# A change to a kernel

A Trainium2 kernel in raw Bass. Each change is traced through the code before it is run; then its result is given, and at the end why.

## The inputs

From the reference program:

~~~python
D_MODEL = 1024
BATCH = 1
SEQ = 512
DEPTH = 1
D_A = D_MODEL
CONV_A_WIDTH = 3
D_R = (D_MODEL * 5) // 4
N_RG_BLOCKS = 10
RG_BLOCK = D_R // N_RG_BLOCKS
CONV_R_WIDTH = 4
RG_C = 8.0
SPLITS = (D_A, 2 * D_A, 3 * D_A, 3 * D_A + D_R, 3 * D_A + 2 * D_R, 3 * D_A + 2 * D_R + D_MODEL)
D_IN = 3 * D_A + 2 * D_R + 2 * D_MODEL
N_EXPERTS = 16
N_GROUPS = 4
EXPERTS_PER_GROUP = N_EXPERTS // N_GROUPS
TOP_K = 2
D_FF_EXPERT = D_MODEL // 2
DN_ALPHA = (2.0 * DEPTH) ** 0.25
DN_BETA = (8.0 * DEPTH) ** -0.25
LN_EPS = 1e-5
kernel_name = 'hybrid_conv_rglru_grouped_moe_deepnorm'
_drawn_inputs = setup_inputs
def setup_inputs(seed: int = 0) -> dict:
    key = jax.random.key(seed)
    ks = jax.random.split(key, 24)
    def nrm(k, shape, scale):
        return jax.random.normal(k, shape, jnp.float32) * scale
    u = jax.random.uniform(ks[10], (DEPTH, D_R), jnp.float32, minval=0.9, maxval=0.999)
    p = u ** (1.0 / RG_C)
    rg_lambda = jnp.log(p) - jnp.log1p(-p)
    return {
        'x': nrm(ks[0], (BATCH, SEQ, D_MODEL), 1.0),
        'w_in': nrm(ks[1], (DEPTH, D_MODEL, D_IN), D_MODEL ** -0.5),
        'conv_a_w': nrm(ks[2], (DEPTH, CONV_A_WIDTH, D_A), CONV_A_WIDTH ** -0.5),
        'w_branch_a': nrm(ks[3], (DEPTH, D_A, D_MODEL), DN_BETA * D_A ** -0.5),
        'conv_r_w': nrm(ks[4], (DEPTH, CONV_R_WIDTH, D_R), CONV_R_WIDTH ** -0.5),
        'conv_r_b': nrm(ks[5], (DEPTH, D_R), 0.01),
        'w_rg_a': nrm(ks[6], (DEPTH, N_RG_BLOCKS, RG_BLOCK, RG_BLOCK), RG_BLOCK ** -0.5),
        'b_rg_a': nrm(ks[7], (DEPTH, N_RG_BLOCKS, RG_BLOCK), 0.01),
        'w_rg_x': nrm(ks[8], (DEPTH, N_RG_BLOCKS, RG_BLOCK, RG_BLOCK), RG_BLOCK ** -0.5),
        'b_rg_x': nrm(ks[9], (DEPTH, N_RG_BLOCKS, RG_BLOCK), 0.01),
        'rg_lambda': rg_lambda,
        'w_branch_r': nrm(ks[11], (DEPTH, D_R, D_MODEL), DN_BETA * D_R ** -0.5),
        'w_out': nrm(ks[12], (DEPTH, D_MODEL, D_MODEL), DN_BETA * D_MODEL ** -0.5),
        'ln1_g': 1.0 + nrm(ks[13], (DEPTH, D_MODEL), 0.02),
        'ln1_b': nrm(ks[14], (DEPTH, D_MODEL), 0.02),
        'w_router': nrm(ks[15], (D_MODEL, N_EXPERTS), D_MODEL ** -0.5),
        'b_router': nrm(ks[16], (N_EXPERTS,), 0.01),
        'w_exp_gate': nrm(ks[17], (DEPTH, N_EXPERTS, D_MODEL, D_FF_EXPERT), D_MODEL ** -0.5),
        'w_exp_up': nrm(ks[18], (DEPTH, N_EXPERTS, D_MODEL, D_FF_EXPERT), D_MODEL ** -0.5),
        'w_exp_down': nrm(ks[19], (DEPTH, N_EXPERTS, D_FF_EXPERT, D_MODEL), DN_BETA * D_FF_EXPERT ** -0.5),
        'ln2_g': 1.0 + nrm(ks[20], (DEPTH, D_MODEL), 0.02),
        'ln2_b': nrm(ks[21], (DEPTH, D_MODEL), 0.02),
    }
def setup_inputs(seed=0):
    import zlib
    import numpy as np
    out = dict(_drawn_inputs(seed))
    spreads = {}
    factors = {'b_rg_a': 84.043, 'b_rg_x': 32.393, 'ln2_g': 25.722, 'ln2_b': 23.947, 'conv_r_b': 2.717}
    for name, (base, spread) in spreads.items():
        noise = np.random.default_rng([zlib.crc32(name.encode()), seed]).standard_normal(out[name].shape)
        drawn = base * np.exp(spread * noise) if base else spread * noise
        out[name] = __import__('jax').numpy.asarray(drawn.astype(out[name].dtype))
    for name, factor in factors.items():
        out[name] = (out[name] * factor).astype(out[name].dtype)
    return out
~~~

## The kernel

This version passes the check below. Parts that the changes do not touch are left out, as marked.

~~~python
from contextlib import ExitStack
import concourse.bass as bass
from concourse import mybir
P = 128
F32 = mybir.dt.float32
F32R = mybir.dt.float32r
BF16 = mybir.dt.bfloat16
I32 = mybir.dt.int32
U32 = mybir.dt.uint32
ACT = mybir.ActivationFunctionType
ALU = mybir.AluOpType
AX = mybir.AxisListType.X
# ... lines 13 to 19 left out
        self.eng, self.sem, self.n = eng, sem, 0
    def link(self, ins):
        ins.then_inc(self.sem, 1)
        self.n = self.n + 1
        self.eng.wait_ge(self.sem, self.n)
# ... lines 25 to 30 left out
def trunk_moe(nc, x, w_in, conv_a_w, w_branch_a, conv_r_w, conv_r_b, w_rg_a, b_rg_a, w_rg_x, b_rg_x,
              rg_lambda, w_branch_r, w_out, ln1_g, ln1_b, w_router, b_router,
              w_exp_gate, w_exp_up, w_exp_down, ln2_g, ln2_b, out):
    _, S, D = x.shape
    DR = conv_r_b.shape[1]
    NE, DF = w_exp_gate.shape[1], w_exp_gate.shape[3]
    GRP = 4
    NG = NE // GRP
    KD, KR, KF = D // P, DR // P, DF // P
    TT = S // P
    ALPHA = 2.0 ** 0.25
    BLOCKS = NE + (2 * S - 1) // (P + 1)
    ROWS = 2 * S
# ... lines 44 to 59 left out
    out2 = out.rearrange("a s d -> (a s) d")
# ... lines 61 to 65 left out
    ys = nc.dram_tensor("ys", (ROWS + P, D), F32, kind="Internal").ap()
    tab = nc.dram_tensor("tab", (BLOCKS * P, 3), I32, kind="Internal").ap()
    with ExitStack() as ctx:
        base = (nc.sbuf_base + 31) // 32 * 32
        def at(name, kib, shape, dt=F32):
            return nc.alloc_sbuf_tensor_at(name, shape, dt, offset=base + int(kib * KIB))
        def sem(name):
            return ctx.enter_context(nc.semaphore(name))
# ... lines 74 to 100 left out
        x1 = at("x1", 186, [P, TT, D])
        ident = at("ident", 202, [P, P])
        before = at("before", 202.5, [P, P])
# ... lines 104 to 113 left out
        slots = at("slots", 206.25, [P, P], BF16)
        pick = at("pick", 206.5, [P, 2, TT, 3], I32)
        lists = at("lists", 206.625, [P, BLOCKS, 3], I32)
# ... lines 117 to 120 left out
        keys = at("keys", 205.3125, [P, 3, TT])
# ... lines 122 to 137 left out
        o_hi = [at(f"o_hi{h}", o, [P, KD, S], F32R) for h, o in enumerate([76, 106])]
        o_lo = [at(f"o_lo{h}", o, [P, KD, S], F32R) for h, o in enumerate([0, 122])]
        st1 = at("st1", 207, [P, TT, 20])
        est = [at(f"est{s}", o, [P, 4, DF]) for s, o in enumerate([16, 24, 32, 40, 106, 114])]
        ehi = [at(f"ehi{s}", o, [P, 4, DF], F32R) for s, o in enumerate([48, 64, 76, 0, 122, 170])]
        elo = [at(f"elo{s}", o, [P, 4, DF], F32R) for s, o in enumerate([56, 96, 84, 8, 130, 178])]
        xe = [at("xe0", 138, [P, D]), at("xe1", 92, [P, D])]
# ... lines 145 to 147 left out
        xe1_lo = at("xe1_lo", 166, [P, KD, P], F32R)
        sg = at("sg", 150, [P, DF])
        hb = at("hb", 152, [P, DF])
        hT_hi = at("hT_hi", 154, [P, KF, P], F32R)
        hT_lo = at("hT_lo", 156, [P, KF, P], F32R)
        yb = [at("yb0", 158, [P, D]), at("yb1", 72, [P, D])]
# ... lines 154 to 163 stand in the diff
        ps6 = [psC[0][:, 0, :], psC[0][:, 1, :], psC[1][:, 0, :], psC[1][:, 1, :], psB[0], psB[1]]
        logit_ps = [psB[0][:, t * NE:(t + 1) * NE] for t in range(TT - 1)] + [psB[1][:, 0:NE]]
        pick_ps = [None, psC[1][:, 0, :], psC[1][:, 1, :]]
        out_ps = [pairs[3], pairs[0], pairs[1], pairs[2]]
        x_landed = [sem(f"x_landed{t}") for t in range(TT)]
        sp_step = sem("sp_step")
# ... lines 170 to 250 left out
        e_landed = [sem(f"e_landed{s}") for s in range(6)]
        gu_hi = sem("gu_hi")
        gu_lo = sem("gu_lo")
        gu_used = sem("gu_used")
        d_hi = sem("d_hi")
        d_lo = sem("d_lo")
        d_used = sem("d_used")
# ... lines 258 to 267 left out
        h_t = sem("h_t")
        h_h = sem("h_h")
        h_l = sem("h_l")
        y_evac = sem("y_evac")
        y_stored = [sem(f"y_stored{p}") for p in range(2)]
        more_stored = sem("more_stored")
        ys_zeroed = sem("ys_zeroed")
# ... lines 275 to 280 stand in the diff
        out_ready = sem("out_ready")
        stored = sem("stored")
        C_CA = lambda k, j: k * KD + j
        C_CR = lambda k, j: 3 * KD + k * KR + j
        C_CB = 3 * KD + 4 * KR
        C_BA, C_BX, C_LAM = C_CB + KR, C_CB + 2 * KR, C_CB + 3 * KR
# ... lines 287 to 290 left out
        def load_expert(sp, b, s, expert=None, again=False):
            if again or b > 0:
                if s < 4:
                    sp.wait_ge(gu_lo, b * 4 + (s - 3))
                else:
                    sp.wait_ge(d_lo, b * 2 + (s - 5))
            if expert is not None:
                sp.wait_ge(gu_lo, 4 * NE)
# ... lines 299 to 308 left out
            sp.dma_start(est[s][:], src).then_inc(e_landed[s], 16)
        @block.sync
        def _(sp):
            def load_x(t):
                sp.dma_start(x1[:, t, :], x2[t * P:(t + 1) * P, :]).then_inc(x_landed[t], 16)
# ... lines 314 to 318 left out
            def part(view, c0, j):
# ... lines 320 to 382 left out
            for q, v in enumerate((ln1_g, ln1_b)):
                sp.dma_start(ln1_gb[q][:], v.to_broadcast([P, D])).then_inc(ln1_landed, 16)
# ... lines 385 to 389 left out
            for t in range(TT - 1):
                sp.wait_ge(x1_done, t + 1)
                sp.dma_start(x1d[t * P:(t + 1) * P, :], x1[:, t, :]).then_inc(x1_stored, 16)
# ... lines 393 to 398 left out
            sp.dma_start(x1d[S - P:S, :], x1[:, TT - 1, :]).then_inc(x1_stored, 16)
            for s in range(4):
                load_expert(sp, 2, s)
            for s in range(4, 6):
                load_expert(sp, 1, s)
            with sp.Fori(3, NE) as b:
                for s in range(4):
                    load_expert(sp, b, s, again=True)
                for s in (4, 5):
# ... lines 408 to 432 stand in the diff
            nc.gpsimd.memset(ones[:], 1.0).then_inc(pool_step, 1)
            nc.gpsimd.memset(zero[:], 0.0).then_inc(pool_step, 1)
            nc.gpsimd.iota(iota_e[:], pattern=[[1, NE]], base=0, channel_multiplier=0,
                           allow_small_or_imprecise_dtypes=True).then_inc(pool_step, 1)
            nc.gpsimd.iota(slots[:], pattern=[[1, P]], base=0, channel_multiplier=0,
                           allow_small_or_imprecise_dtypes=True).then_inc(pool_step, 1)
            pool.wait_ge(pool_step, 4)
            nc.gpsimd.affine_select(out=ident[:], in_=ones[:], compare_op=ALU.is_equal, fill=0.0,
# ... lines 441 to 454 left out
            for q, row in enumerate((S, ROWS)):
# ... lines 456 to 462 left out
            for n in range(2 * TT):
                pool.wait_ge(tile_done, 21 + n)
                pool.dma_start(ys[n * P:(n + 1) * P, :], zero[:]).then_inc(ys_zeroed, 16)
            pool.wait_ge(tab_cleared, 16)
            pool.wait_ge(trash_zeroed, 16)
            pool.wait_ge(ys_zeroed, 16 * 2 * TT)
            def gather(b, idx):
                pool.indirect_dma_start(out=xe[b % 2][:], out_offset=None, in_=x1d,
                                        in_offset=bass.IndirectOffsetOnAxis(ap=idx, axis=0),
                                        bounds_check=S - 1, oob_is_err=False).then_inc(xe_landed[b % 2], 16)
            def scatter(b, idx):
# ... lines 474 to 480 stand in the diff
                gather(e, pick0[:, e:e + 1])
            pool.wait_ge(dest_done, 1)
            for n in range(2):
                for t in range(TT):
                    pool.indirect_dma_start(
                        out=tab, out_offset=bass.IndirectOffsetOnAxis(ap=dest[:, n, t:t + 1], axis=0),
                        in_=pick[:, n, t, :], in_offset=None).then_inc(scat, 16)
            pool.wait_ge(scat, 16 * 2 * TT)
            pool.dma_start(lists[:], tab.rearrange("(b p) w -> p b w", p=P)).then_inc(lists_landed, 16)
            pool.wait_ge(lists_landed, 16)
            for b in range(3, NE):
                pool.wait_ge(xe_t, b - 1)
# ... lines 493 to 500 stand in the diff
                with pool.Fori(0, more) as i:
                    pool.wait_ge(more_stored, i * 16 + 16)
                    pool.wait_ge(xe_t, i + NE)
                    pool.dma_start(cur[:], tab[ds(i * P + NE * P, P), :]).then_inc(cur_landed, 16)
                    pool.wait_ge(cur_landed, i * 16 + 16)
                    pool.sem_inc(pool_step, 1)
                    pool.indirect_dma_start(out=xe[0][:], out_offset=None, in_=x1d,
                                            in_offset=bass.IndirectOffsetOnAxis(ap=cur[:, 0:1].bitcast(U32), axis=0)
                                            ).then_inc(more_landed, 16)
                    pool.wait_ge(y_evac, i * 2 + (2 * NE + 2))
                    pool.sem_inc(pool_step, 1)
# ... lines 512 to 520 stand in the diff
                pe.wait_ge(x_landed[t], 16)
                if t >= 2:
                    pe.wait_ge(xt_lo, t - 1)
                for k in range(KD):
                    mm = pe.transpose(psC[t % 2][:, k // 4, (k % 4) * P:(k % 4 + 1) * P],
                                      x1[:, t, k * P:(k + 1) * P], ident[:])
                mm.then_inc(xt_t, 1)
            def early_warm(n):
                for _ in range(n):
                    pe.matmul(psB[1][:, 0:P], ones[:], ones[:], start=True, stop=True)
            def first_half(ks):
                m_hi, m_lo = (buf[:, :, 0:SH] for buf in (xT_hi, xT_lo))
                for k in ks:
                    pe.matmul(psA[0][:, 0:SH], whi[0][:, k, :], m_hi[:, k, :], start=(k == 0), stop=False)
                    pe.matmul(psA[0][:, 0:SH], whi[0][:, k, :], m_lo[:, k, :], start=False, stop=False)
                    pe.matmul(psA[0][:, 0:SH], wlo[0][:, k, :], m_hi[:, k, :], start=False, stop=(k == KD - 1))
# ... lines 537 to 550 left out
            pe.transpose(psB[0][:, 0:NROW], rows[0:NROW, :], ident[0:NROW, 0:NROW]).then_inc(chan_t, 1)
            def product(bank, stat, moving, K, ready=None):
                (s_hi, s_lo), (m_hi, m_lo) = stat, moving
                for k in range(K):
# ... lines 555 to 558 left out
                    mm = pe.matmul(bank, s_lo[:, k, :], m_hi[:, k, :], start=False, stop=(k == K - 1))
# ... lines 560 to 567 left out
            def rg(j, p, first=False):
# ... lines 569 to 572 left out
                for n in range(2):
                    pe.matmul(psB[n], rg_hi[p][:, n, :], xc_hi[:], start=True, stop=False)
                    pe.matmul(psB[n], rg_hi[p][:, n, :], xc_lo[:], start=False, stop=False)
                    mm = pe.matmul(psB[n], rg_lo[p][:, n, :], xc_hi[:], start=False, stop=True)
                mm.then_inc(rg_done, 1)
# ... lines 578 to 625 left out
            def out_tile(h, t, between={}):
# ... lines 627 to 629 left out
                for k in range(KD):
# ... lines 631 to 639 left out
                    mm = pe.matmul(out_ps[t][:, h, :], mg_hi[:, k, cols], o_lo[h][:, k, :], start=False,
                                   stop=(k == KD - 1))
                mm.then_inc(o_done, 1)
            def r_back(t, h):
                pe.wait_ge(r_done, h * TT + t + 1)
                for k in range(4 * h, 4 * h + 4):
                    mm = pe.transpose(out_ps[t][:, h, (k % 4) * P:(k % 4 + 1) * P],
# ... lines 647 to 654 left out
            def router_part(t, ks):
                for k in ks:
                    mm = pe.matmul(logit_ps[t], x1T[:, t, k, :], wr[:, k, :],
# ... lines 658 to 691 left out
            for q in range(TT):
                mm = pe.matmul(psB[1][:, TT * NE:(TT + 1) * NE], ones_b[:], sel[:, q, :],
                               start=(q == 0), stop=(q == TT - 1))
            mm.then_inc(pos_done, 1)
            def rows_t(b, p, landed, count):
                pe.wait_ge(landed, count)
                if not (isinstance(b, int) and b == 0):
                    pe.wait_ge(xe_l, b)
                for k in range(KD):
                    mm = pe.transpose(psC[0][:, k // 4, (k % 4) * P:(k % 4 + 1) * P],
                                      xe[p][:].rearrange("p (c k) -> p k c", k=KD)[:, k, :], ident[:])
                mm.then_inc(xe_t, 1)
            def gate_up(b, first=False, parts=range(4), rows=None):
                x_hi, x_lo = rows or (xe_hi, xe_lo)
                if not first:
                    pe.wait_ge(xe_l, b + 1)
                for s in parts:
                    if first and s < 2:
                        pe.wait_ge((x0_l, xe_l)[s], 1)
                    if s % 2 == 0 and not first:
                        pe.wait_ge((silu_done, h_done)[s // 2], b)
                    pe.wait_ge(gu_lo, b * 4 + (s + 1))
                    for k in range(4):
                        q = 4 * (s % 2) + k
                        pe.matmul(psA[s // 2], x_hi[:, q, :], ehi[s][:, k, :], start=(q == 0), stop=False)
                        pe.matmul(psA[s // 2], x_hi[:, q, :], elo[s][:, k, :], start=False, stop=False)
                        mm = pe.matmul(psA[s // 2], x_lo[:, q, :], ehi[s][:, k, :], start=False,
                                       stop=(q == KD - 1))
                    mm.then_inc(gu_used, 1)
            def hidden_t(b, first=False):
                pe.wait_ge(h_done, b + 1)
                if not first:
                    pe.wait_ge(h_l, b)
                for k in range(KF):
# ... lines 726 to 736 stand in the diff
                        for n in range(2):
                            at_k = 2 * q + n
                            pe.matmul(psB[n], hT_hi[:, k, :], ehi[4 + s][:, at_k, :], start=(k == 0), stop=False)
                            pe.matmul(psB[n], hT_hi[:, k, :], elo[4 + s][:, at_k, :], start=False, stop=False)
                            mm = pe.matmul(psB[n], hT_lo[:, k, :], ehi[4 + s][:, at_k, :], start=False,
                                           stop=(k == KF - 1))
                    mm.then_inc(d_used, 1)
            def picks(e):
                for q in range(TT):
                    mm = pe.matmul(pick_ps[e][:, 0:2], chosen_by[:, e - 1, q, :], tokid[:, q, :],
                                   start=(q == 0), stop=(q == TT - 1))
                mm.then_inc(pick_t, 1)
            warm(6, psB[0])
            pe.wait_ge(x1_done, TT - 1)
            pe.wait_ge(x1_half, 1)
            for k in range(KD):
                if k == 4:
                    pe.wait_ge(x1_done, TT)
                for t in range(TT):
                    if k == 0:
                        pe.wait_ge(first_done, t + 1)
                    mm = pe.matmul(psC[0][:, k // 4, (k % 4) * P:(k % 4 + 1) * P], x1[:, t, k * P:(k + 1) * P],
                                   first_by[:, t, :], start=(t == 0), stop=(t == TT - 1))
                if k == 3:
                    mm.then_inc(x0_t, 1)
                    pe.wait_ge(by_done, 1)
                    picks(1)
            mm.then_inc(xe_t, 1)
            gate_up(0, first=True, parts=range(1))
            pe.wait_ge(by_done, 2)
            picks(2)
            gate_up(0, first=True, parts=range(1, 2))
            rows_t(1, 1, xe_landed[1], 16)
            gate_up(0, first=True, parts=range(2, 4))
            gate_up(1, parts=range(2), rows=(xe1_hi, xe1_lo))
            hidden_t(0, first=True)
            gate_up(1, parts=range(2, 4), rows=(xe1_hi, xe1_lo))
            rows_t(2, 0, xe_landed[0], 16)
            down(0, first=True)
            hidden_t(1)
            def turn(b, p, landed, count):
                gate_up(b)
                rows_t(b + 1, p, landed, count)
                down(b - 1)
                hidden_t(b)
            with pe.Fori(1, NE // 2 - 1) as i:
# ... lines 783 to 815 stand in the diff
                mm.then_inc(sum_done, 1)
        @block.scalar
        def _(act):
            A = nc.scalar.activation
            def hi(N, p, K=KD, first=False):
                n, half = N
                act.wait_ge(w_landed[p], half * 16 + 16)
                if not first:
                    act.wait_ge(tile_done, n - 1)
                A(whi[p][:, 0:K, :], wst[p][:, 0:K, :], ACT.Copy).then_inc(w_hi, 1)
            for t in range(TT):
                act.wait_ge(xt_t, t + 1)
                A(xT_hi[:, :, t * P:(t + 1) * P], psC[t % 2][:].rearrange("p a (b c) -> p (a b) c", c=P),
                  ACT.Copy).then_inc(xt_hi, 1)
# ... lines 830 to 833 left out
            A(decay[:, 1, :], chan[:, C_LAM:C_LAM + KR], ACT.Abs).then_inc(decay_act, 1)
            act.wait_ge(decay_act, 1)
            A(decay[:, 2, :], decay[:, 1, :], ACT.Exp, scale=-1.0).then_inc(decay_act, 1)
            def conv_start(j, p, first=False):
# ... lines 838 to 840 left out
                A(xc[p][:], psA[p], ACT.Identity, bias=_col(chan, C_CB, j),
                  scale=_col(chan, C_CR(3, 0), j)).then_inc(xc_start, 1)
            def rg_round(j, p, first=False):
                j, half = j
                act.wait_ge(rg_landed[p], half * 32 + 32)
                if not first:
                    act.wait_ge(rg_done, j - 1)
                A(rg_hi[p][:], rg_st[p][:], ACT.Copy).then_inc(rgw_hi, 1)
            def xc_round(j, p, first=False):
# ... lines 850 to 852 left out
                A(xc_hi[:], xc[p][:], ACT.Copy).then_inc(xc_h, 1)
            def sigmoids(j, p, first=False):
# ... lines 855 to 858 left out
                A(ig[p][:], psB[1], ACT.Sigmoid, bias=_col(chan, C_BX, j)).then_inc(gate_done, 1)
# ... lines 860 to 880 left out
            with act.Fori(0, KD // 2) as i:
                for q in range(2):
                    j, m = 2 * i + q, 3 * q
                    N = lambda n: (6 * i + (N_A + m + n), 3 * i + (N_A + m + n) // 2)
                    act.wait_ge(tile_done, 6 * i + (N_A + m + 1))
                    act.wait_ge(v_done, j)
                    A(tmp[0][:], ps6[m], ACT.Copy).then_inc(c_read, 1)
# ... lines 888 to 891 left out
                    A(tmp[2][:], tmp[1][:], ACT.Identity, bias=0.0, scale=_col(chan, C_CA(2, 0), j)).then_inc(t_start, 1)
                    if q == 0:
                        A(tf[:, ds(i * QC, QC)], zf[:, ds(i * QC, QC)], ACT.Tanh, scale=-0.5)
                        A(zf[:, ds(i * QC, QC)], zf[:, ds(i * QC, QC)], ACT.Exp).then_inc(a_done, 1)
                    hi(N(4), m % 2)
                    act.wait_ge(u_done, j + 1)
                    A(_tile(u_hi, j), tmp[3][:], ACT.Copy).then_inc(u_h, 1)
# ... lines 899 to 901 left out
            with act.Fori(0, KD // 2) as i:
                for p in range(2):
                    act.wait_ge(tile_done, 2 * i + (N_BA + p + 1))
                    A(_tile(ya, 2 * i + p), psA[p], ACT.Copy).then_inc(ya_done, 1)
                    hi((2 * i + (N_BA + p + 2), i + (N_BA + p + 2) // 2), p)
                    if p == 0:
                        act.wait_ge(a_done, i + 1)
                        A(tf[:, ds(i * QC, QC)], tf[:, ds(i * QC, QC)], ACT.Sqrt).then_inc(sq_done, 1)
            act.wait_ge(bt_done, 4)
            with act.Fori(0, KR // 2) as i:
                for p in range(2):
# ... lines 913 to 915 left out
                    A(yr[p][:], psB[p], ACT.Copy).then_inc(y_sq, 1)
                    hi((2 * i + (N_YR + p + 2), i + (N_YR + p + 2) // 2), p)
                    act.wait_ge(y_q, j + 1)
                    A(tmp[2][:], tmp[1][:], ACT.Sigmoid, scale=GELU_S * GELU_A).then_inc(y_sig, 1)
            def hg_round(j):
                act.wait_ge(hg_done, j + 1)
                A(_tile(hg_hi, j), _tile(ibuf, j), ACT.Copy).then_inc(hg_h, 1)
            act.wait_ge(hg_done, KR)
            with act.Fori(0, KD // 2) as i:
                for p in range(2):
                    act.wait_ge(tile_done, 2 * i + (N_GA + p + 1))
                    act.wait_ge(m_done, 2 * i + p)
                    A(tmp[6][:], psA[p], ACT.Sigmoid).then_inc(ga_read, 1)
# ... lines 929 to 947 left out
            for j in range(KD):
# ... lines 949 to 951 left out
                A(_tile(mg_hi, j), tmp[1][:], ACT.Copy).then_inc(mg_h, 1)
                if j in (3, 4, 5, 6):
                    o_round(j - 3)
            def e_round(b, s, first=False):
                act.wait_ge(e_landed[s], b * 16 + 16)
                if not first:
                    if s < 4:
                        act.wait_ge(gu_used, b * 4 + (s - 3))
                    else:
                        act.wait_ge(d_used, b * 2 + (s - 5))
                A(ehi[s][:], est[s][:], ACT.Copy).then_inc(gu_hi if s < 4 else d_hi, 1)
            act.wait_ge(mg_l, KD)
            def rT_copy(t, halves=(0, 1)):
                lo, n = 4 * halves[0], 4 * len(halves)
                A(x1T[:, t, lo:lo + n], out_ps[t][:, halves[0]:halves[-1] + 1, :].rearrange("p a (k c) -> p (a k) c", c=P),
                  ACT.Copy).then_inc(x1T_done, 1)
            def std(t):
                act.wait_ge(var_done, t + 1)
                A(st1[:, t, 15:16], st1[:, t, 14:15], ACT.Sqrt).then_inc(std_done, 1)
# ... lines 971 to 996 left out
            A(r16[1][:], r16[0][:], ACT.Exp).then_inc(exp_done, 1)
# ... lines 998 to 1000 left out
            def rows_round(b, first=False):
                act.wait_ge(xe_t, b + 1)
                if not first:
                    act.wait_ge(gu_used, b * 4)
                A(xe_hi[:], psC[0][:].rearrange("p a (k c) -> p (a k) c", c=P), ACT.Copy).then_inc(xe_h, 1)
# ... lines 1006 to 1008 left out
            def silu(b, first=False):
                act.wait_ge(gu_used, b * 4 + 2)
                if not first:
                    act.wait_ge(h_done, b)
                A(sg[:], psA[0], ACT.Silu).then_inc(silu_done, 1)
            def hidden_round(b, first=False):
                act.wait_ge(h_t, b + 1)
                if not first:
                    act.wait_ge(d_used, b * 2)
                A(hT_hi[:], psC[1][:, 0, :].rearrange("p (k c) -> p k c", c=P), ACT.Copy).then_inc(h_h, 1)
            def y_out(b, s):
                act.wait_ge(d_used, b * 2 + 2)
                if b < 2:
                    act.wait_ge(lists_landed, 16)
                else:
                    act.wait_ge(y_stored[b % 2], b // 2 * 16)
                A(yb[b % 2][:, s * DF:(s + 1) * DF], psB[s], ACT.Copy,
                  scale=lists[:, b, 2:3].bitcast(F32)).then_inc(y_evac, 1)
# ... lines 1027 to 1045 left out
            A(xe1_hi[:], psC[0][:].rearrange("p a (k c) -> p (a k) c", c=P), ACT.Copy).then_inc(xe_h, 1)
            silu(0, first=True)
            e_round(1, 2)
            e_round(1, 3)
            hidden_round(0, first=True)
            e_round(2, 0)
            e_round(2, 1)
            silu(1)
            act.wait_ge(xe_t, 3)
            A(xe_hi[:], psC[0][:].rearrange("p a (k c) -> p (a k) c", c=P), ACT.Copy).then_inc(xe_h, 1)
            e_round(2, 2)
            e_round(2, 3)
            e_round(1, 4)
            e_round(1, 5)
            hidden_round(1)
            for s in range(2):
                y_out(0, s)
# ... lines 1063 to 1080 stand in the diff
                        e_round(b, s)
                    rows_round(b)
                    silu(b)
                    for s in range(2):
                        e_round(b, 4 + s)
                    hidden_round(b)
                    act.wait_ge(d_used, b * 2 + 2)
                    act.wait_ge(more_stored, i * 16 + 16)
                    A(yb[0][:], pairs[3][:].rearrange("p a s -> p (a s)"), ACT.Copy,
                      scale=lists[:, ds(b, 1), 2].bitcast(F32)).then_inc(y_evac, 2)
# ... lines 1091 to 1093 left out
        def _(dve):
            V = nc.vector
            chain = Chain(dve, dve_step)
            def lo(N, p, K=KD):
                dve.wait_ge(w_hi, N + 1)
                V.tensor_tensor(wlo[p][:, 0:K, :], wst[p][:, 0:K, :], whi[p][:, 0:K, :],
                                ALU.subtract).then_inc(w_lo, 1)
            for t in range(TT):
                dve.wait_ge(xt_hi, t + 1)
                V.tensor_tensor(xT_lo[:, :, t * P:(t + 1) * P],
                                psC[t % 2][:].rearrange("p a (b c) -> p (a b) c", c=P),
                                xT_hi[:, :, t * P:(t + 1) * P], ALU.subtract).then_inc(xt_lo, 1)
# ... lines 1106 to 1108 left out
            V.tensor_copy(chan[:, 0:NROW], psB[0][:, 0:NROW]).then_inc(chan_ready, 1)
# ... lines 1110 to 1131 left out
            def rg_rest(j, p):
                dve.wait_ge(rgw_hi, j + 1)
                V.tensor_tensor(rg_lo[p][:], rg_st[p][:], rg_hi[p][:], ALU.subtract).then_inc(rgw_lo, 1)
            def conv_rest(j, p):
                dve.wait_ge(xc_start, j + 1)
                for k in (2, 1, 0):
                    d = 3 - k
                    ins = V.scalar_tensor_tensor(xc[p][:, d:S], psA[p][:, 0:S - d], _col(chan, C_CR(k, 0), j),
# ... lines 1140 to 1142 left out
                ins.then_inc(xc_done, 1)
            def xc_rest(j, p):
                dve.wait_ge(xc_h, j + 1)
                V.tensor_tensor(xc_lo[:], xc[p][:], xc_hi[:], ALU.subtract).then_inc(xc_l, 1)
# ... lines 1147 to 1176 left out
            def gated_conv(i):
                for q in range(2):
                    j, m = 2 * i + q, 3 * q
                    N = 6 * i + (N_A + m)
# ... lines 1181 to 1214 left out
            for n, v in enumerate((wr, wr_b)):
                ins = V.tensor_reduce(wr_sum[:, n, :], v[:].rearrange("p k e -> p e k"), AX, ALU.add)
# ... lines 1217 to 1271 left out
            def e_rest(b, s):
                if s < 4:
                    dve.wait_ge(gu_hi, b * 4 + (s + 1))
                else:
                    dve.wait_ge(d_hi, b * 2 + (s - 3))
                V.tensor_tensor(elo[s][:], est[s][:], ehi[s][:], ALU.subtract).then_inc(gu_lo if s < 4 else d_lo, 1)
# ... lines 1278 to 1311 left out
            def variance(u, n, count, eps=LN_EPS):
                dve.wait_ge(stats_done, count)
                for v in range(u, u + n):
                    ins = V.bn_aggr(stat[:, 24 + 2 * v:26 + 2 * v],
                                    stat[:, 12 * v:12 * v + 12].rearrange("p (a c) -> p a c", c=6))
                chain.link(ins)
                for v in range(u, u + n):
                    ins = V.tensor_scalar(stat[:, 28 + v:29 + v], stat[:, 25 + 2 * v:26 + 2 * v], eps, 0.25,
                                          ALU.add, ALU.mult)
                ins.then_inc(var_done, 1)
            def rstd(u, n, count):
                dve.wait_ge(std_done, count)
                chain.link(V.reciprocal(stat[:, 32 + u:32 + u + n], stat[:, 30 + u:30 + u + n]))
                for v in range(u, u + n):
                    ins = V.scalar_tensor_tensor(stat[:, 34 + v:35 + v], stat[:, 32 + v:33 + v],
# ... lines 1327 to 1330 left out
            def scale_rows(row, src, u, gb, done):
                chain.link(V.scalar_tensor_tensor(row, src, stat[:, 24 + 2 * u:25 + 2 * u], gb[:, 0, :],
                                                  ALU.subtract, ALU.mult))
                V.scalar_tensor_tensor(row, row, stat[:, 38 + u:39 + u], gb[:, 1, :],
                                       ALU.mult, ALU.add).then_inc(done, 1)
# ... lines 1336 to 1361 left out
            def beats(o, v):
                o = o[:].rearrange("p g (a b) -> p g a b", b=4)
                for d, mine, other in ((1, o[:, :, 0:3, 0], o[:, :, 0:3, 3]),
# ... lines 1365 to 1367 left out
                    ins = V.tensor_tensor(other, v[:, :, d:4], v[:, :, 0:4 - d], ALU.is_gt)
# ... lines 1369 to 1371 left out
            for t in range(TT):
                dve.wait_ge(logit_done, max(t + 1, TT - 1))
                ins = V.scalar_tensor_tensor(lb[:, t, :], logit_ps[t], st1[:, t, 18:19],
# ... lines 1375 to 1390 left out
            for e in range(3):
                ins = V.tensor_scalar(keys[:, e, :], sel[:, :, e], -1000.0, 1000.0, ALU.mult, ALU.add)
# ... lines 1393 to 1398 left out
            def listed(e):
                dve.wait_ge(key_done, e + 1)
                for t in range(TT):
                    ins = V.tensor_scalar(chosen_by[:, e - 1, t, :], slots[:], keys[:, e, t:t + 1], None, ALU.is_equal)
                ins.then_inc(by_done, 1)
            def picked(e):
                dve.wait_ge(pick_t, e)
                V.tensor_scalar(pick0[:, e:e + 1], pick_ps[e][:, 0:1], pick_ps[e][:, 1:2],
                                None, ALU.add).then_inc(pick_done, 1)
            for e in range(3):
                V.tensor_tensor(keys[:, e, :], keys[:, e, :], at_pos[:, :, e], ALU.add).then_inc(key_done, 1)
# ... lines 1410 to 1434 left out
            def rows_half(q):
                dve.wait_ge((x0_h, xe_h)[q], 1)
                V.tensor_tensor(xe_lo[:, 4 * q:4 * q + 4], psC[0][:, q, :].rearrange("p (k c) -> p k c", c=P),
                                xe_hi[:, 4 * q:4 * q + 4], ALU.subtract).then_inc((x0_l, xe_l)[q], 1)
# ... lines 1439 to 1449 left out
            for n in range(2):
                ins = V.scalar_tensor_tensor(pick[:, n, :, 2].bitcast(F32), r1[5 + n][:], 1.0 / ALPHA, r1[8][:],
                                             ALU.mult, ALU.mult)
            ins.then_inc(dest_done, 1)
# ... lines 1454 to 1456 left out
            def rows_rest(b):
                dve.wait_ge(xe_h, b + 1)
                V.tensor_tensor(xe_lo[:], psC[0][:].rearrange("p a (k c) -> p (a k) c", c=P), xe_hi[:],
                                ALU.subtract).then_inc(xe_l, 1)
            def hidden(b, first=False):
                dve.wait_ge(silu_done, b + 1)
                dve.wait_ge(gu_used, b * 4 + 4)
                if not first:
                    dve.wait_ge(h_t, b)
                V.tensor_tensor(hb[:], sg[:], psA[1], ALU.mult).then_inc(h_done, 1)
            def hidden_rest(b):
                dve.wait_ge(h_h, b + 1)
                V.tensor_tensor(hT_lo[:], psC[1][:, 0, :].rearrange("p (k c) -> p k c", c=P), hT_hi[:],
                                ALU.subtract).then_inc(h_l, 1)
# ... lines 1471 to 1482 left out
            V.tensor_tensor(xe1_lo[:], psC[0][:].rearrange("p a (k c) -> p (a k) c", c=P), xe1_hi[:],
                            ALU.subtract).then_inc(xe_l, 1)
# ... lines 1485 to 1490 left out
            chain.link(V.tensor_scalar(owner, owner, float(NE - 1), None, ALU.min))
# ... lines 1492 to 1494 left out
            e_rest(0, 4)
            e_rest(1, 2)
            e_rest(1, 3)
            hidden_rest(0)
            e_rest(0, 5)
            e_rest(2, 0)
            e_rest(2, 1)
            hidden(1)
            rows_rest(2)
            e_rest(2, 2)
            e_rest(2, 3)
            e_rest(1, 4)
            e_rest(1, 5)
            hidden_rest(1)
# ... lines 1509 to 1531 stand in the diff
                with dve.Fori(0, more) as i:
                    b = i + NE
                    for s in range(4):
                        e_rest(b, s)
                    rows_rest(b)
                    hidden(b)
# ... lines 1538 to 1543 stand in the diff
                moments([pairs[t][:, h, :] for h in range(2)], t % 2)
# ... lines 1545 to 1554 stand in the diff
    act.wait_ge(var_done, count + 1)
    act.activation(stat[:, 30 + u:30 + u + n], stat[:, 28 + u:28 + u + n], ACT.Sqrt).then_inc(std_done, 1)
def _tile(buf, j):
    if isinstance(j, int):
        return buf[:, j, :]
    return buf[:, ds(j, 1), :].rearrange("p a s -> p (a s)")
# ... lines 1561 to 1583 left out
~~~

## The check

Each version is built for the chip and then run in the instruction-level simulator with its race detector on. The run must end, and the outputs must be finite and agree with the reference within bounds. A version can fail by a data race, a semaphore race, a deadlock, NaN or inf, wrong values, a read of memory that it has not written, or a refusal by the build. The simulator fills memory that was never written with NaN and refuses most reads of bytes that still belong to an earlier tile. The race detector takes semaphore waits and drains, with what follows from them, as order. Queue order serves between TensorE's matmuls and transposes, except in the row-tile case below; on another engine it does not order a compute instruction's write after an earlier compute instruction's read, whatever the distance. It also counts as data races, when nothing orders them, two engines on one PSUM bank and 32-partition quadrant, reads included; two matmuls from different row tiles of one tiling mode into one bank and quadrant; and two Pool instructions in which different Q7 cores both read or both write the same 16 partitions, the cores being counted from each operand's start partition. A wait on an engine's compute instruction covers its earlier compute instructions. Most reads of SBUF or PSUM bytes last written under another tensor's name are refused, padding included.

## Change 1, to the kernel above

~~~diff
--- before.py
+++ after.py
@@ -154,10 +154,17 @@
         last_hi = at("last_hi", 72, [P, D], F32R)
         last_lo = at("last_lo", 92, [P, D], F32R)
         last_by = at("last_by", 104, [P, S], F32R)
-        ln2_gb = at("ln2_gb", 162, [P, 2, D])
+        ln2_gb = at("ln2_gb", 0, [P, 2, D])
+        dl_hi = [at(f"dl_hi{n}", 16 + 8 * n, [P, 4, DF], F32R) for n in range(2)]
+        dl_lo = [at(f"dl_lo{n}", 32 + 8 * n, [P, 4, DF], F32R) for n in range(2)]
+        h15_hi = at("h15_hi", 158, [P, KF, P], F32R)
+        h15_lo = at("h15_lo", 160, [P, KF, P], F32R)
+        prev_hi = at("prev_hi", 162, [P, D], F32R)
+        prev_lo = at("prev_lo", 166, [P, D], F32R)
+        prev_by = [at(f"prev_by{t}", o, [P, P], F32R) for t, o in enumerate([202.5, 203.5, 204, 205.5])]
         chosen_by = at("chosen_by", 152, [P, 2, TT, P], BF16)
         first_by = at("first_by", 150, [P, TT, P])
-        yg = at("yg", 0, [P, 2, TT, D])
+        yg = [[at(f"yg{n}{t}", o + 4 * n, [P, D]) for t, o in enumerate([48, 56, 64, 96])] for n in range(2)]
         pairs = [ctx.enter_context(nc.psum_tensor(f"ps{n}", [P, 2, S], F32)) for n in "CDAB"]
         psC = pairs[0:2]
         psA, psB = ([pair[:, i, :] for i in range(2)] for pair in pairs[2:4])
@@ -275,6 +282,9 @@
         last_l = sem("last_l")
         last_listed = sem("last_listed")
         pre_done = sem("pre_done")
+        pair_done = sem("pair_done")
+        got_again = sem("got_again")
+        again_done = sem("again_done")
         sum_done = sem("sum_done")
         ln2_landed = sem("ln2_landed")
         got = [sem(f"got{t}") for t in range(TT)]
@@ -408,25 +418,33 @@
                     load_expert(sp, b - 1, s, again=True)
             for s in (4, 5):
                 load_expert(sp, NE - 1, s)
+            def load_pair(t, landed):
+                for n in range(2):
+                    sp.dma_start(yg[n][t][:], ys[n * S + t * P:n * S + (t + 1) * P, :]).then_inc(landed, 16)
+            sp.wait_ge(y_stored[0], (NE // 2 - 1) * 16)
+            sp.wait_ge(y_stored[1], (NE // 2 - 2) * 16)
+            sp.wait_ge(more_stored, 16)
+            sp.wait_ge(gu_used, 4 * NE - 2)
+            for t in range(TT):
+                load_pair(t, got[t])
             sp.wait_ge(plan_done, 2)
             more = sp.value_load(plan[0:1, 7:8], min_val=0, max_val=BLOCKS - NE)
             with sp.If(more > 0):
+                sp.wait_ge(d_used, 2 * NE)
                 with sp.Fori(0, more) as i:
                     e = sp.value_load(plan[0:1, ds(i, 1)], min_val=0, max_val=NE - 1)
                     for s in range(6):
                         load_expert(sp, i + NE, s, expert=e, again=True)
+                sp.wait_ge(more_stored, more * 16 + 16)
+                for t in range(TT):
+                    load_pair(t, got_again)
+            sp.wait_ge(gu_used, 4 * NE)
+            sp.wait_ge(more_stored, more * 16 + 16)
             for n, v in enumerate((ln2_g, ln2_b)):
                 sp.dma_start(ln2_gb[:, n, :], v.to_broadcast([P, D])).then_inc(ln2_landed, 16)
-            for p in range(2):
-                sp.wait_ge(y_stored[p], (NE // 2 - 1) * 16)
-            sp.wait_ge(gu_used, 4 * NE)
-            sp.wait_ge(more_stored, more * 16 + 16)
-            for t in range(TT):
-                for n in range(2):
-                    sp.dma_start(yg[:, n, t, :], ys[n * S + t * P:n * S + (t + 1) * P, :]).then_inc(got[t], 16)
             for t in range(TT):
                 sp.wait_ge(out_ready, t + 1)
-                sp.dma_start(out2[t * P:(t + 1) * P, :], yg[:, 0, t, :]).then_inc(stored, 16)
+                sp.dma_start(out2[t * P:(t + 1) * P, :], yg[0][t][:]).then_inc(stored, 16)
             sp.wait_ge(stored, 16 * TT)
         @block.gpsimd
         def _(pool):
@@ -474,7 +492,7 @@
                 pool.wait_ge(y_evac, b * 2 + 2)
                 pool.indirect_dma_start(out=ys, out_offset=bass.IndirectOffsetOnAxis(ap=idx, axis=0),
                                         in_=yb[b % 2][:], in_offset=None, bounds_check=ROWS - 1,
-                                        oob_is_err=False).then_inc(y_stored[b % 2] if b < NE - 2 else more_stored, 16)
+                                        oob_is_err=False).then_inc(y_stored[b % 2] if b < NE - 3 else more_stored, 16)
             pool.wait_ge(x1_stored, 16 * TT)
             for e in (1, 2):
                 pool.wait_ge(pick_done, e)
@@ -493,8 +511,11 @@
                 gather(b, lists[:, b, 0:1].bitcast(U32))
                 if b >= 4:
                     scatter(b - 4, lists[:, b - 4, 1:2].bitcast(U32))
-            for b in range(NE - 4, NE - 1):
+            for b in range(NE - 4, NE - 2):
                 scatter(b, lists[:, b, 1:2].bitcast(U32))
+            for t in range(TT):
+                pool.wait_ge(got[t], 32)
+                nc.gpsimd.tensor_tensor(yg[0][t][:], yg[0][t][:], x1[:, t, :], ALU.add).then_inc(pre_done, 1)
             pool.wait_ge(plan_done, 2)
             more = pool.value_load(plan[0:1, 7:8], min_val=0, max_val=BLOCKS - NE)
             with pool.If(more > 0):
@@ -512,9 +533,6 @@
                     pool.indirect_dma_start(out=ys, out_offset=bass.IndirectOffsetOnAxis(ap=cur[:, 1:2].bitcast(U32),
                                                                                          axis=0),
                                             in_=yb[0][:], in_offset=None).then_inc(more_stored, 16)
-            for t in range(TT):
-                pool.wait_ge(got[t], 32)
-                nc.gpsimd.tensor_tensor(yg[:, 0, t, :], yg[:, 0, t, :], x1[:, t, :], ALU.add).then_inc(pre_done, 1)
         @block.tensor
         def _(pe):
             def x_back(t):
@@ -726,11 +744,11 @@
                     mm = pe.transpose(psC[1][:, 0, k * P:(k + 1) * P],
                                   hb[:].rearrange("p (c k) -> p k c", k=KF)[:, k, :], ident[:])
                 mm.then_inc(h_t, 1)
-            def down(b, first=False):
+            def down(b, first=False, parts=range(2)):
                 pe.wait_ge(h_l, b + 1)
                 if not first:
                     pe.wait_ge(y_evac, b * 2)
-                for s in range(2):
+                for s in parts:
                     pe.wait_ge(d_lo, b * 2 + (s + 1))
                     for q in range(2):
                         k = 2 * s + q
@@ -783,33 +801,51 @@
                 turn(2 * i, 1, xe_landed[1], i * 16 + 16)
                 turn(2 * i + 1, 0, xe_landed[0], i * 16 + 16)
             turn(NE - 2, 1, xe_landed[1], NE // 2 * 16)
-            gate_up(NE - 1, parts=range(2))
-            down(NE - 2)
-            gate_up(NE - 1, parts=range(2, 4))
+            def last_down():
+                pe.wait_ge(h_l, NE)
+                for s in range(2):
+                    pe.wait_ge(d_lo, NE * 2 - 1 + s)
+                    for q in range(2):
+                        k = 2 * s + q
+                        for n in range(2):
+                            at_k = 2 * q + n
+                            pe.matmul(psA[n], h15_hi[:, k, :], dl_hi[s][:, at_k, :], start=(k == 0), stop=False)
+                            pe.matmul(psA[n], h15_hi[:, k, :], dl_lo[s][:, at_k, :], start=False, stop=False)
+                            mm = pe.matmul(psA[n], h15_lo[:, k, :], dl_hi[s][:, at_k, :], start=False,
+                                           stop=(k == KF - 1))
+                    mm.then_inc(d_used, 1)
+            gate_up(NE - 1)
+            down(NE - 2, parts=range(1))
             hidden_t(NE - 1)
-            down(NE - 1)
+            down(NE - 2, parts=range(1, 2))
+            last_down()
             pe.wait_ge(plan_done, 2)
             more = pe.value_load(plan[0:1, 7:8], min_val=0, max_val=BLOCKS - NE)
             with pe.If(more > 0):
-                pe.wait_ge(last_l, 2)
+                pe.wait_ge(last_l, 4)
                 with pe.Fori(0, more) as i:
                     rows_t(i + NE, 0, more_landed, i * 16 + 16)
                     gate_up(i + NE)
                     hidden_t(i + NE)
                     down(i + NE)
+                pe.wait_ge(y_evac, (more + NE) * 2)
+                pe.wait_ge(again_done, TT)
             for t in range(TT):
-                pe.wait_ge(pre_done, t + 1)
-                if t == TT - 1:
-                    pe.wait_ge(y_evac, (more + NE) * 2)
+                pe.wait_ge(pair_done, t + 1)
+                if t == 2:
+                    pe.wait_ge(y_evac, NE * 2)
+                    pe.wait_ge(last_l, 4)
+                for h in range(2):
+                    pe.matmul(pairs[t][:, h, :], ident[:], yg[0][t][:, h * S:(h + 1) * S], start=True, stop=False)
+                if t == 0:
+                    pe.wait_ge(last_listed, 2)
                     pe.wait_ge(last_l, 2)
                 for h in range(2):
-                    for n in range(2):
-                        pe.matmul(pairs[t][:, h, :], ident[:], yg[:, n, t, h * S:(h + 1) * S],
-                                  start=(n == 0), stop=False)
-                if t == 0:
-                    pe.wait_ge(last_listed, 1)
-                    pe.wait_ge(last_l, 2)
+                    for part in (prev_hi, prev_lo):
+                        pe.matmul(pairs[t][:, h, :], prev_by[t][:], part[:, h * S:(h + 1) * S], start=False, stop=False)
                 for h in range(2):
+                    if t == 0:
+                        pe.wait_ge(last_l, 3 + h)
                     for part in (last_hi, last_lo):
                         mm = pe.matmul(pairs[t][:, h, :], last_by[:, t * P:(t + 1) * P], part[:, h * S:(h + 1) * S],
                                        start=False, stop=(part is last_lo))
@@ -1063,18 +1099,24 @@
             for b in range(2, NE - 1):
                 turn(b)
             silu(NE - 1)
+            act.wait_ge(gu_lo, 4 * NE)
+            for n in range(2):
+                act.wait_ge(e_landed[4 + n], NE * 16)
+                A(dl_hi[n][:], est[4 + n][:], ACT.Copy).then_inc(d_hi, 1)
+            act.wait_ge(h_t, NE)
+            act.wait_ge(y_stored[0], (NE // 2 - 1) * 16)
+            A(h15_hi[:], psC[1][:, 0, :].rearrange("p (k c) -> p k c", c=P), ACT.Copy).then_inc(h_h, 1)
             for s in range(2):
-                y_out(NE - 2, s)
-            e_round(NE - 1, 4)
-            e_round(NE - 1, 5)
-            hidden_round(NE - 1)
-            act.wait_ge(y_stored[1], (NE // 2 - 1) * 16)
+                act.wait_ge(d_used, (NE - 1) * 2)
+                A(prev_hi[:, s * DF:(s + 1) * DF], psB[s], ACT.Copy, scale=lists[:, NE - 2, 2:3].bitcast(F32)).then_inc(y_evac, 1)
+            act.wait_ge(more_stored, 16)
             for s in range(2):
                 act.wait_ge(d_used, NE * 2)
-                A(last_hi[:, s * DF:(s + 1) * DF], psB[s], ACT.Copy, scale=lists[:, NE - 1, 2:3].bitcast(F32)).then_inc(y_evac, 1)
+                A(last_hi[:, s * DF:(s + 1) * DF], psA[s], ACT.Copy, scale=lists[:, NE - 1, 2:3].bitcast(F32)).then_inc(y_evac, 1)
             act.wait_ge(plan_done, 2)
             more = act.value_load(plan[0:1, 7:8], min_val=0, max_val=BLOCKS - NE)
             with act.If(more > 0):
+                act.wait_ge(pair_done, TT)
                 with act.Fori(0, more) as i:
                     b = i + NE
                     for s in range(4):
@@ -1509,23 +1551,40 @@
             with dve.Fori(2, NE - 1) as b:
                 turn(b)
             dve.wait_ge(lists_landed, 16)
-            token, tail = keys[:, 0, :], keys[:, 1, :]
-            chain.link(V.tensor_copy(token[:, 0:1], lists[:, NE - 1, 0:1]))
-            for t in range(TT):
-                ins = V.tensor_scalar(tail[:, t:t + 1], token[:, 0:1], -float(t * P), None, ALU.add)
-            chain.link(ins)
-            for t in range(TT):
-                ins = V.tensor_scalar(last_by[:, t * P:(t + 1) * P], slots[:], tail[:, t:t + 1], None, ALU.is_equal)
-            ins.then_inc(last_listed, 1)
-            e_rest(NE - 1, 4)
+            def placed(e, token, tail, out):
+                chain.link(V.tensor_copy(token, lists[:, e, 0:1]))
+                for t in range(TT):
+                    ins = V.tensor_scalar(tail[:, t:t + 1], token, -float(t * P), None, ALU.add)
+                chain.link(ins)
+                for t in range(TT):
+                    ins = V.tensor_scalar(out(t), slots[:], tail[:, t:t + 1], None, ALU.is_equal)
+                ins.then_inc(last_listed, 1)
+            def last_weights(n):
+                dve.wait_ge(d_hi, NE * 2 - 1 + n)
+                V.tensor_tensor(dl_lo[n][:], est[4 + n][:], dl_hi[n][:], ALU.subtract).then_inc(d_lo, 1)
+            def remainder(ps, e, y_hi, y_lo, s, count):
+                dve.wait_ge(y_evac, count)
+                half = slice(s * DF, (s + 1) * DF)
+                V.scalar_tensor_tensor(y_lo[:, half], ps[s], lists[:, e, 2:3].bitcast(F32),
+                                       y_hi[:, half], ALU.mult, ALU.subtract).then_inc(last_l, 1)
+            def pair(t):
+                dve.wait_ge(pre_done, t + 1)
+                V.tensor_tensor(yg[0][t][:], yg[0][t][:], yg[1][t][:], ALU.add).then_inc(pair_done, 1)
+            placed(NE - 1, keys[:, 0, 0:1], keys[:, 1, :], lambda t: last_by[:, t * P:(t + 1) * P])
+            last_weights(0)
             hidden(NE - 1)
-            hidden_rest(NE - 1)
-            e_rest(NE - 1, 5)
+            last_weights(1)
+            dve.wait_ge(h_h, NE)
+            V.tensor_tensor(h15_lo[:], psC[1][:, 0, :].rearrange("p (k c) -> p k c", c=P), h15_hi[:],
+                            ALU.subtract).then_inc(h_l, 1)
+            placed(NE - 2, keys[:, 0, 1:2], keys[:, 2, :], lambda t: prev_by[t][:])
+            pair(0)
             for s in range(2):
-                dve.wait_ge(y_evac, NE * 2 - 1 + s)
-                half = slice(s * DF, (s + 1) * DF)
-                V.scalar_tensor_tensor(last_lo[:, half], psB[s], lists[:, NE - 1, 2:3].bitcast(F32),
-                                       last_hi[:, half], ALU.mult, ALU.subtract).then_inc(last_l, 1)
+                remainder(psB, NE - 2, prev_hi, prev_lo, s, NE * 2 - 3 + s)
+            for t in range(1, TT):
+                pair(t)
+            for s in range(2):
+                remainder(psA, NE - 1, last_hi, last_lo, s, NE * 2 - 1 + s)
             dve.wait_ge(plan_done, 2)
             more = dve.value_load(plan[0:1, 7:8], min_val=0, max_val=BLOCKS - NE)
             with dve.If(more > 0):
@@ -1538,6 +1597,10 @@
                     e_rest(b, 4)
                     e_rest(b, 5)
                     hidden_rest(b)
+                dve.wait_ge(got_again, 2 * TT * 16)
+                for t in range(TT):
+                    chain.link(V.tensor_tensor(yg[0][t][:], yg[0][t][:], yg[1][t][:], ALU.add))
+                    V.tensor_tensor(yg[0][t][:], yg[0][t][:], x1[:, t, :], ALU.add).then_inc(again_done, 1)
             dve.wait_ge(ln2_landed, 32)
             def summed(t):
                 dve.wait_ge(sum_done, t + 1)
@@ -1545,10 +1608,12 @@
                 variance(t % 2, 1, 2 * TT + 2 * t + 2, LN_EPS / ALPHA ** 2)
             summed(0)
             for t in range(TT):
-                if t + 1 < TT:
+                if 0 < t < TT - 1:
                     summed(t + 1)
                 rstd(t % 2, 1, TT + 1 + t)
-                scale_rows(yg[:, 0, t, :], pairs[t][:].rearrange("p a s -> p (a s)"), t % 2, ln2_gb, out_ready)
+                scale_rows(yg[0][t][:], pairs[t][:].rearrange("p a s -> p (a s)"), t % 2, ln2_gb, out_ready)
+                if t == 0:
+                    summed(1)
 def _halves(row, S):
     return [row[:, h * S:(h + 1) * S] for h in range(2)]
 def _std(act, count, var_done, std_done, stat, u, n):
~~~

### Trace

1. The hunks, in order.
 - Placement: `ln2_gb` moves to 0..8 KiB. `dl_hi` takes 16..32 and `dl_lo` 32..48. `h15_hi/lo` take 158..162, `prev_hi/lo` 162..170, and `prev_by` four 0.5 KiB tiles at 202.5, 203.5, 204 and 205.5. `yg` becomes eight tiles in 48..72 and 96..104.
 - Semaphores: `pair_done`, `got_again` and `again_done` are new.
 - SP: `yg` loads move before the `plan` read, ln2 loads after it, with a reload if `more > 0`.
 - Pool: scatter 14 is dropped, scatter 13 counts on `more_stored`, and the x1 adds move up.
 - PE: `gate_up(15)` is whole, `down(14)` is split around `hidden_t(15)`, `last_down` goes into psA, and the final sums gain the prev terms.
 - ACT: `dl_hi`, `h15_hi`, `prev_hi`, and `last_hi` from psA.
 - DVE: `placed`, `last_weights`, `remainder`, `pair`, and a reordered final loop.

2. Scatter counts, NE = 16. `b < NE - 3` sends 0..12 to `y_stored`: evens 0,2,..,12 are seven (112), odds 1..11 are six (96). SP waits for `(NE // 2 - 1) * 16` = 112 and `(NE // 2 - 2) * 16` = 96, both totals. Block 13 gives `more_stored` 16. The Pool loop ends with scatter(11) at b = 15; `range(NE - 4, NE - 2)` adds 12 and 13. The counts agree.

3. Do the `yg` loads overwrite live weights? The tiles cover `ehi0` (48), `elo0` (56), `ehi1` (64) and `elo1` (96). `gu_used` at 4*16-2 = 62 is reached after part s=1 of `gate_up(15)`, their last reader on PE. DVE's reads of `ehi0/1` precede `gu_lo` 61 and 62, which PE awaited. The neighbours `last_hi` 72..76, `last_lo` 92..96 and `last_by` 104..106 are not touched. This closes for the main path.

4. `dl_hi[0]`, `dl_hi[1]` lie on `est0`, `est1`. ACT waits `gu_lo, 4 * NE` = 64, so all DVE reads of est0..3 for expert 15 are complete. ACT's own reads are ordered too, since each `gu_hi` was awaited by DVE before `gu_lo`. Source: `e_landed[4 + n]` at 256 is the sixteenth load. `dl_lo` on `est2`, `est3` is written after `d_hi` 31 and 32; those follow ACT's wait on 64. `d_hi` stood at 30 from experts 0..14, `d_lo` likewise, and `last_down` waits 31 and 32.

5. Does the new order deadlock? `gate_up(15)` needs `silu_done` 15, `h_done` 15 and `gu_lo` up to 64, from turns for block 14. The bodies of the ACT and DVE turns are left out; the old tail, which began with `silu(15)`, `y_out(14)` and `e_round(15, 4)`, fixes the counts they leave.
 ACT's `silu(15)` needs `gu_used` 62. Then `d_hi` 31 frees DVE's `last_weights(0)`, and `hidden(15)` needs `gu_used` 64. PE has meanwhile issued `down(14)` part 0: `h_l` 15, `y_evac` 28, `d_lo` 29, all met. `hidden_t(15)` needs `h_done` 16. ACT then needs `h_t` 16 and `y_stored[0]` 112; scatter(12) needs only `y_evac` 26. `h_h` 16 frees `h_l` 16, which frees `last_down`. No cycle.

6. Is `h15` safe on yb0? Its last reader is scatter(12), the seventh increment, awaited by ACT; DVE's `h15_lo` follows through `h_h`. `y_out(14)`, which would have used yb0, is gone. `last_hi` on yb1 follows `more_stored` 16, scatter(13)'s completion. The Trainium skill's page on DMA says the full count means that all data has landed, and these waits are for full counts.

7. PSUM. `down(14)` keeps a group open in psB across transposes into psC[1]. Those are other banks, and the skill's PSUM page confines `first_mm` clearing to its own bank, so part 1 still adds to part 0. `last_down` writes psA after `h_l` 16, which follows `hidden(15)` (reader of psA[1]) and through it `silu_done` 16 (psA[0]). ACT reads psB[s] after `d_used` 30. DVE reads psB[s] after `y_evac` 29+s: at s=0 ACT may be on psB[1], a different bank. For psA the counts are 31+s and `d_used` 32. No shared bank.

8. `prev_hi`, `prev_lo` at 162..170 lie over `xe1_lo` (166) and possibly `xe1_hi`, whose line is left out. Block 1's gate reads ended long before; `gu_used` chains cover them. `last_lo` on xe1: `rows_t(15)` read it before `xe_t` 16, which precedes `xe_l` 16.

9. `prev_by[0]` lies on `before`, whose reader fed the position matmuls that DVE awaited. What stands at 203.5, 204 and 205.5 is left out in lines 104..113. Printed neighbours: `keys` is 48 bytes from 205.3125, ending near 205.36; `prev_by[3]` is 205.5..206; `slots` starts at 206.25. No printed overlap; a hidden live tile such as `plan` or `stat` cannot be excluded or shown.

10. `placed` reuses `keys`. Second call: token `keys[:, 0, 1:2]`, tail `keys[:, 2, :]`, both different from the first call's. Copy and tail are chained before pointer use. Reads of `keys[:, 2]` in `listed(2)` precede `by_done` 2, then `pick_t`, which DVE awaited. `last_listed` 2 follows. Token minus 128t matched with slots 0..127 gives a [slot, token] stationary, the same form as `last_by`.

11. Do tokens of expert 14 arrive once? `ys` is zeroed before any scatter, so rows of blocks 14 and 15 stay zero and come through the prev and last matmuls. Each hi/lo pair carries the routing scale from `lists[:, e, 2:3]`. Nothing is lost or doubled.

12. Pool's add waits `got[t]` 32, both DMAs. DVE's `pair(t)` waits `pre_done`, so `yg[1][t]` has landed as well. Operands are SBUF F32 starting at partition 0, legal for Pool. `pair(0)` precedes the psB remainders; it depends on SP, Pool and `more_stored`, none of which waits for later DVE work.

13. Final sums. t=0 uses psC[0], last read for block 15's rows before `xe_l` 16. It waits `last_l` 2 and `last_listed` 2, then 3 and 4 per half; each last term is written before use. t=1 uses psC[1], whose DVE read ended at `h_l` 16. t=2 and 3 use psA and psB; `y_evac` 32 and `last_l` 4 precede the first matmul of t=2. DVE's output into `yg[0][t]` follows `sum_done` t+1, after PE's reads.

14. `ln2_gb` 0..8 covers exactly `ehi3`; `gu_used` 64 releases it. The DVE order is now var(0), rstd(0), scale(0), var(1), var(2), rstd(1), scale(1), var(3), and so on. Each `rstd` needs `std_done` 5+t, whose variance comes before it. The page on VectorE warns that its queue does not make a read after write safe; here `chain.link` waits stand between statistic and use. Slot 0's `stat` at t=2 is rewritten only after later chained waits that cover scale(0).

15. If `more > 0`: SP waits `d_used` 32 before overwriting est0..3. ACT waits `pair_done` 4 before overwriting `yg` with expert weights. The reload follows `more_stored`, `got_again` is awaited at 2*4*16 = 128, and `again_done` 4 gates PE. This closes as well.

16. Weighing: no printed line shows a fault. The riskiest new access is `dl_hi` and `dl_lo` over the staging tiles, closed by `act.wait_ge(gu_lo, 4 * NE)`; next is the early `yg` load, closed by `gu_used` 62. The remaining doubt is the left-out neighbours of `prev_by`. The forecast is a pass.

Verdict before the run: it passes the check (chance of passing: 82 in 100).

### Result

The version deadlocked.

~~~text
DeadlockException: Deadlock detected!
simulate(): machine quiescent with 21 timeline(s) still parked — deadlock:
  core 0 I-4567: parked on SemWait { wait: SyncWait { sync_type: semaphore, id: 163, ant_name: Some("var_done"), wait_mode: sem_ge_imm, wait_value: Some(5), wait_reg: None }, receive_overhead_ns: 8 }
  core 0 I-5652: parked on SemWait { wait: SyncWait { sync_type: semaphore, id: 190, ant_name: Some("dve_step"), wait_mode: sem_ge_imm, wait_value: Some(177), wait_reg: None }, receive_overhead_ns: 7 }
[cut]
~~~

## Trying a fix

The printed part of the message parks one timeline on `dve_step` at 177 and another on `var_done` at 5; the other timelines are cut. `Chain.link` adds one to `self.n` when the code is built, but the semaphore rises only when the instruction runs. Change 1 puts `chain.link(V.tensor_tensor(...))` in a loop over `TT` inside `dve.If(more > 0)`. With the branch skipped, `self.n` is four ahead of `dve_step`, so the first link after the branch, at the latest the one in `variance` for `summed(0)`, waits for increments that never come. Its `var_done` increment, the fifth after four for the first norm, is never issued, which likely parks ACT's `_std`. The repair can order the two adds without touching the chain's count. A count on `again_done`, which is used only in this branch, does so; balancing the skipped path would need an Else.

~~~diff
--- before.py
+++ after.py
@@ -830,5 +830,5 @@
                     down(i + NE)
                 pe.wait_ge(y_evac, (more + NE) * 2)
-                pe.wait_ge(again_done, TT)
+                pe.wait_ge(again_done, 2 * TT)
             for t in range(TT):
                 pe.wait_ge(pair_done, t + 1)
@@ -1600,5 +1600,6 @@
                 dve.wait_ge(got_again, 2 * TT * 16)
                 for t in range(TT):
-                    chain.link(V.tensor_tensor(yg[0][t][:], yg[0][t][:], yg[1][t][:], ALU.add))
+                    V.tensor_tensor(yg[0][t][:], yg[0][t][:], yg[1][t][:], ALU.add).then_inc(again_done, 1)
+                    dve.wait_ge(again_done, 2 * t + 1)
                     V.tensor_tensor(yg[0][t][:], yg[0][t][:], x1[:, t, :], ALU.add).then_inc(again_done, 1)
             dve.wait_ge(ln2_landed, 32)
~~~

With no link left in the branch, the built count and `dve_step` agree whether or not it runs. Inside it the waits are for 1, 3, 5 and 7, each before the second add of its pair, and PE waits for all eight. Each uncounted increment is issued after the wait. The remaining risk is a fault that the stall hid: the new loop order has not run to the end, and the left-out neighbours of `prev_by` stay unknown. Chance of passing: 80 in 100.

The patched version passed the check.

The patched version passed the check; it was not run on a chip. The run bears out the cause, and the patch cures the fault while giving up nothing of the change. That `more` was 0 in the run is inferred from the parked waits, so the new counts on `again_done` inside the branch are not shown to have run. The try marked the link to ACT's `_std` as likely: its wait on `var_done` is printed, but the call is in left-out lines. An `Else` that pays the four increments would be another place to mend.

## Why change 1 failed

The rule comes from the code. `self.n = self.n + 1` runs once for each `link` call when the kernel is built, while `ins.then_inc(self.sem, 1)` counts only if the instruction runs. A link inside a runtime `If` therefore makes every later link depend on which way the branch goes. Before the change, the printed DVE lines of that branch counted on semaphores of their own and called no `chain.link`.

A chip would hang too (not run): the Trainium skill's page on debugging hangs lists unsatisfiable semaphore waits as a cause.

The trace in hindsight. Step 15 went wrong. It followed only the case where the branch runs and closed with "This closes as well", without asking what the new lines leave behind when the branch is skipped. It never quoted the line `chain.link(V.tensor_tensor(yg[0][t][:], yg[0][t][:], yg[1][t][:], ALU.add))`.

Step 14 then relied on the later links: "`chain.link` waits stand between statistic and use". It assumed that each of those waits could be met. The printed `Chain` class and the place of the new links under `dve.If(more > 0)` were enough to test that. Step 16's "no printed line shows a fault" is therefore false as well.

Step 5's "No cycle" holds for the tail of expert 15, but it says nothing of a wait whose increments are skipped.

The counts in step 2 and the `d_hi` and `d_lo` counts in step 4 recount correctly, and the patched version, which leaves those lines alone, passed.

To carry over. When a change adds a helper that counts increments in Python inside a runtime `If`, compare that count with the semaphore for the skipped branch as well as the taken one, at the first later wait outside the branch.
